# A change to a kernel

A Trainium2 kernel in raw Bass for eight cores. Each change is traced through the code before it is run; then its result is given, and at the end why.

## The inputs

From the reference program:

~~~python
D_MODEL = 1024
BATCH = 1
SEQ = 512
DEPTH = 1
DEC_BATCH = 1
DEC_SEQ = 64
PAST_LEN = 128
CHUNK = 64
D_MIX = D_MODEL
D_A = D_MIX // 2
DK_A = 128
DV_A = 128
H_A = D_A // DV_A
A_CONV = 4
D_B = D_MIX // 4
B_BLOCKS = 4
B_BW = D_B // B_BLOCKS
B_CONV = 4
RG_C = 8.0
D_C = D_MIX - D_A - D_B
H_C = 4
DK_C = D_C // H_C
DV_C = D_C // H_C
N_MEM = 256
MEM_HEADS = 4
MEM_HEAD_DIM = D_MODEL // MEM_HEADS
D_FF = 2816
FFN_CONV = 3
RMS_EPS = 1e-6
IN_SIZES = (3 * D_A, D_A, H_A, H_A, D_B, D_B, H_C * DK_C, H_C * DK_C, D_C, D_C)
N_IN = sum(IN_SIZES)
kernel_name = "hybrid_gdn_rglru_hgrn2_stream_step"
~~~

The reference program's inputs, by name, type and shape, before any split over the cores:

~~~text
x_prompt: float32 [1, 512, 1024]
x_sample: float32 [1, 64, 1024]
cache_mem_k: float32 [1, 1, 256, 4, 256]
cache_mem_v: float32 [1, 1, 256, 4, 256]
state_a_conv: float32 [1, 1, 3, 1536]
state_a_S: float32 [1, 1, 4, 128, 128]
state_b_conv: float32 [1, 1, 3, 256]
state_b_h: float32 [1, 1, 256]
state_c_S: float32 [1, 1, 4, 64, 64]
state_ffn_conv: float32 [1, 1, 2, 5632]
mem_prompt: float32 [1, 256, 1024]
norm_mix: float32 [1, 1024]
w_in: float32 [1, 1024, 3592]
a_conv_w: float32 [1, 4, 1536]
a_A_log: float32 [1, 4]
a_dt_bias: float32 [1, 4]
a_norm: float32 [1, 128]
b_conv_w: float32 [1, 4, 256]
b_conv_b: float32 [1, 256]
b_w_r: float32 [1, 4, 64, 64]
b_b_r: float32 [1, 256]
b_w_i: float32 [1, 4, 64, 64]
b_b_i: float32 [1, 256]
b_lambda: float32 [1, 256]
c_lb_logits: float32 [1, 256]
c_norm: float32 [1, 64]
w_out: float32 [1, 1024, 1024]
norm_attn: float32 [1, 1024]
norm_mem: float32 [1, 1024]
w_q: float32 [1, 1024, 1024]
w_k: float32 [1, 1024, 1024]
w_v: float32 [1, 1024, 1024]
w_o: float32 [1, 1024, 1024]
norm_ffn: float32 [1, 1024]
w_up: float32 [1, 1024, 5632]
ffn_conv_w: float32 [1, 3, 5632]
ffn_conv_b: float32 [1, 5632]
w_down: float32 [1, 2816, 1024]
norm_final: float32 [1024]
~~~

## The kernel

This version passes the check below. Parts that the changes do not touch are left out, as marked.

~~~python
from contextlib import ExitStack
import concourse.bass as bass
from concourse import mybir
F32 = mybir.dt.float32
F32R = mybir.dt.float32r
U32 = mybir.dt.uint32
ALU = mybir.AluOpType
ACT = mybir.ActivationFunctionType
AX_X = mybir.AxisListType.X
CORES = 8
P = 128
D = 1024
KC = D // P
PROMPT = 512
SAMPLE = 64
L = PROMPT
TILES = L // P
OWN = TILES - 1
O0 = OWN * P
HALO = 2
KEEP = -(-PROMPT // (CORES - 1))
KEEP += KEEP % 2
W = KEEP + HALO
# ... lines 24 to 32 stand in the diff
N0 = L - N
FROM = N0 - O0
HEADS = 4
N_MEM = 256
D_FF = 2816
NF = D_FF // P
WIDE = 512
FB = D_FF // (WIDE // 2)
EPS = 1e-6
LEVELS = 7
class Steps:
    def __init__(self, sem, rounds):
        self.sem, self.value, self.made = sem, {}, 0
        for r, names in rounds:
            for name in names:
                assert (r, name) not in self.value, (r, name)
                self.value[(r, name)] = len(self.value) + 1
    def at(self, r, name):
        return self.sem, self.value[(r, name)]
    def did(self, r, name):
        self.made += 1
        assert self.value[(r, name)] == self.made, (r, name)
        return self.sem, 1
COL = {"mix": 0, "attn": 8, "ffn": 16, "mem": 24, "a_w": 32, "b_w": 80, "b_b": 88, "b_r": 90, "b_i": 92,
# ... lines 57 to 60 left out
OUTS = [("gates", 0)] + [("b_x", i) for i in range(2)] + [("k", i) for i in range(4)] + [("v", i) for i in range(4)]
# ... lines 62 to 65 left out
G_OF = {o: g for g, o in enumerate(OUTS)}
COLS = {kind: 2 * HEADS if kind == "gates" else P if kind in NARROW else 256 if kind == "c_g" else WIDE for kind, i in OUTS}
K_OF = {kind: min(KC, D // n) for kind, n in COLS.items()}
SLOTS = [(g, j) for g, (kind, i) in enumerate(OUTS) for j in range((NF if kind == "down" else KC) // K_OF[kind])]
FIRST_SLOT, LAST_SLOT = {}, {}
for _n, (_g, _j) in enumerate(SLOTS):
    FIRST_SLOT.setdefault(_g, _n)
    LAST_SLOT[_g] = _n
W_IN_COL = {"gates": 2048, "q": 0, "k": 512, "v": 1024, "z": 1536, "b_x": 2056, "bg_cq": 2312, "c_f": 2824,
            "c_i": 3080, "c_g": 3336}
RAW, HL = 4, 3
CONV = ("b_x", "k", "v")
CONV_BANK = 3
BLOCK_OF = {"k": 4, "v": 8}
ROWS_OF = {"q": N, "bg_cq": N, "z": N, "c_g": N, "w_out": W, "w_q": W, "w_o": W, "up": W, "down": W}
LATE = ("w_out", "w_q", "w_o", "up", "down")
FIRST_LATE = FIRST_SLOT[G_OF[("w_out", 0)]]
def splits(n):
    return OUTS[SLOTS[n][0]][0] in NARROW + ("w_k", "w_v")
SPLIT = [n for n in range(len(SLOTS)) if splits(n)]
NTH = {n: q for q, n in enumerate(SPLIT)}
SPLIT_BUFFER, SPLIT_BEFORE, SPLIT_AFTER, _last_use = {}, {}, {}, {}
for _n, _q in NTH.items():
    SPLIT_BUFFER[_n] = _q % HL
# ... lines 90 to 109 stand in the diff
_turn, _last = 0, {}
for _g, (_kind, _i) in enumerate(OUTS):
    if _kind in ("w_k", "w_v"):
        BANK[_g] = 0
        _used = (0, 1)
    elif _kind in ("q", "bg_cq", "z", "c_g"):
        BANK[_g] = int(_kind in ("bg_cq", "c_g"))
        TURN_BANK[_g] = 2
        _used = (BANK[_g],)
    elif _kind in LATE:
        BANK[_g] = _turn % 2
# ... lines 121 to 124 left out
        BANK[_g] = _i if _kind in ("c_f", "c_i") else _g % 3
# ... lines 126 to 137 left out
def mixer_tasks():
# ... lines 139 to 141 left out
    def task(name, items, pe, rest, after=(), behind=()):
# ... lines 143 to 146 left out
    for half in range(2):
        last = f"K{HALF * half + HALF - 1}"
        for ph in inverse_phases():
            pe, rest = {"c": (0, 2.4), "T5": (0.5, 1.0), "Y5": (0.5, 1.2), "T6": (1.0, 1.0), "Y6": (1.0, 1.0)}.get(ph, (0.9, 1.0 if ph[0] == "T" else 1.3))
# ... lines 151 to 153 left out
        own = int(c == OWN)
# ... lines 155 to 160 left out
    for c in range(TILES):
        for ph in hg_phases(c):
            pe, rest = {"v": (0.3, 1.2), "a0": (0.9, 0.1), "kd": (0, 2.0), "kdt": (0.3, 1.2), "o": (0.5 + 0.9 * (c == OWN), 2.0)}.get(
# ... lines 164 to 179 left out
MO_ORDER = (2, 0, 3, 1)
STEP_COST = {"w_k": 1.4, "w_v": 1.4, "c_g": 0.43, "c_i": 0.7}
def schedule():
    out = [("start",)]
    def parts(kind, i=0):
        g = G_OF[(kind, i)]
        got, low = [], []
        for n in range(FIRST_SLOT[g], LAST_SLOT[g] + 1):
            for k in range(K_OF[kind]):
                got += [("part", g, n, k)] + low
                low = []
            for m in [m for m in SPLIT if SPLIT_AFTER.get(m) == n]:
                if OUTS[SLOTS[m][0]][0] in ("w_k", "w_v"):
# ... lines 193 to 198 stand in the diff
    def turned(kind, i=0):
        g = G_OF[(kind, i)]
        return [("rows", g)], [("turn", g), ("post", g)]
    def period(kind, i, within, after):
        got = posted(kind, i)
        return got[:4] + within + got[4:] + after
    def posted(kind, i):
        got = parts(kind, i)
        n = max(n for n, x in enumerate(got) if x[0] == "part") + 1
        return got[:n] + [("post", G_OF[(kind, i)])] + got[n:]
    first, got = parts("gates"), posted("b_x", 0)
# ... lines 210 to 238 left out
    while tasks:
        able = [name for name, (items, pe, rest, after, behind) in tasks.items()
                if all(ready.get(x, now + 1) <= now for x in after) and all(x in ready for x in behind)]
        if able:
            items, pe, rest, after, behind = tasks.pop(able[0])
# ... lines 244 to 254 left out
    def cut(items, *at):
        got, n = [[]], 0
        for x in items:
            if len(got) <= len(at) and n == at[len(got) - 1] and x[0] == "part":
                got.append([])
            n += x[0] == "part"
            got[-1].append(x)
        return got
# ... lines 263 to 267 left out
    turn, post = turned("w_q", 0)[1]
    out += a + [turn] + b + [post, ("att", 0, "s"), ("att", 0, "exp")] + c + [("att", 0, "norm")] + d
    out += [("att", 0, "pt")] + e + turned("w_q", 1)[0] + [("att", 0, "pv0")]
    turn, post = turned("w_q", 1)[1]
    out += [turn, post, ("att", 0, "pv1"), ("att", 1, "s"), ("att", 1, "exp")]
    a, b, c, d = cut(parts("w_o", 0), 2, 3, 4)
    out += a + [("att", 1, "norm")] + b + [("att", 1, "pt")] + c + [("att", 1, "pv0"), ("att", 1, "pv1")] + d + [("res", 2, 0)]
    a, b = cut(parts("w_o", 1), 2)
# ... lines 276 to 286 stand in the diff
    assert len(set(parts_of)) == len(parts_of) and sorted(parts_of, key=lambda x: x[1:3]) == sorted(parts_of)
    assert [x[1] for x in out if x[0] == "w" and x[2] == x[3] - 1] == SPLIT
    return out
LN_SCALE = -2.4260151319598084
def build(nc, x, cache_mem_k, cache_mem_v, state_a_conv, state_a_S, c_state, x_own, mem_prompt, mem_cols, b_w_diag, params,
# ... lines 292 to 294 left out
    with ctx:
        def sb(name, shape, dt=F32, into=ctx):
            return into.enter_context(nc.sbuf_tensor("t_" + name, shape, dt))
        def sem(name):
            return ctx.enter_context(nc.semaphore(name))
        x_pk = sb("x_pk", [P, 2, PACK])
        raw = sb("raw", [P, RAW, KC * P])
        ident = sb("ident", [P, P])
        ones = sb("ones", [P, P])
        half_ones = sb("half_ones", [P, P])
        upto_m = sb("upto_m", [P, P])
        lev = sb("lev", [P, LEVELS, P])
# ... lines 307 to 318 stand in the diff
        NS = sb("NS", [P, L])
        SQ = sb("SQ", [P, 2, L])
# ... lines 321 to 340 left out
        ckT = sb("ckT", [P, 2, L], into=mix_ctx)
# ... lines 342 to 352 left out
        hK = sb("hK", [P, 2, P], into=mix_ctx)
# ... lines 354 to 357 left out
        hQ, att = (xbT[:, i, :].rearrange("p (a b i) -> p a b i", a=2, b=2) for i in range(2))
# ... lines 359 to 366 left out
        late_ctx = ExitStack()
# ... lines 368 to 375 left out
        rows_f = sb("rows_f", [P, 2, PACK], into=late_ctx)
        f_tail = sb("f_tail", [P, FB, 4, HALO], into=late_ctx)
        last_raw = sb("last_raw", [P, LAST_RAW, KC * P], into=late_ctx)
# ... lines 379 to 385 stand in the diff
        pg = [ctx.enter_context(nc.psum_tensor(f"pg{i}", [P, 2, 512], F32)) for i in range(2)]
        pm = ctx.enter_context(nc.psum_tensor("pm", [P, 4, 512], F32))
        A, B, C, DD = (pm[:, i, :] for i in range(4))
# ... lines 389 to 395 left out
        def bank(b):
            return pg[b // 2][:, b % 2, :]
# ... lines 398 to 401 left out
        def hg_bank(l):
            return pg[1][:, 1, :] if l % 2 else DD
# ... lines 404 to 412 left out
        def q32(b):
            return slice(32 * b, 32 * b + 32)
# ... lines 415 to 420 left out
        def over(m, h):
            return m.unsqueeze(1).to_broadcast([m.shape[0], h, m.shape[1]])
# ... lines 423 to 428 left out
        def operand(kind, kk):
            if kind in LATE:
                return {"w_out": mixT, "w_o": qT, "down": F}.get(kind, xw)[:, kk, :]
# ... lines 432 to 439 stand in the diff
            i = BUFFER[n]
            return raw[:, i, :] if i < RAW else more_raw[:, i - RAW, :] if i < RAW + MORE_RAW else last_raw[:, i - RAW - MORE_RAW, :]
# ... lines 442 to 461 left out
        def by_k(ap, kind):
            return ap[:, 0:K_OF[kind] * COLS[kind]].rearrange("p (k n) -> p k n", k=K_OF[kind])
# ... lines 464 to 479 left out
        slot_done = sem("slot_done")
# ... lines 481 to 488 left out
        for kind in ("k", "v", "b_x"):
# ... lines 490 to 492 left out
        for kind in ("gates", "w_q", "bg_cq", "z", "c_g"):
            after_dve[kind] = ["evac"]
        for kind in ("w_k", "w_v"):
# ... lines 496 to 511 left out
        final_pool = Steps(sem("final_pool"), [(0, ["w"])])
# ... lines 513 to 528 left out
        def own(c, names):
            return names if c == OWN else []
# ... lines 531 to 557 left out
        hg_pe = Steps(sem("hg_pe"), [(c, ["v"] + own(c, [f"A{l}" for l in range(LEVELS + 1)]) + ["kd"] + own(c, ["o"]) + ["S"]
                                      + own(c, ["ss"])) for c in range(TILES)])
        hg_dve = Steps(sem("hg_dve"), [(c, own(c, ["q0", "dk1", "dq1"] + [
            x for l in range(1, LEVELS + 1) for x in [f"qa{l}", f"qb{l}", f"att{l - 1}"] + (
                [f"dk{l + 1}", f"dq{l + 1}"] if l < LEVELS else [f"att{l}"])]) + [
# ... lines 563 to 569 stand in the diff
        mem_act = Steps(sem("mem_act"), [(0, ["sq0", "sq1", "ln", "exp"])] + [(1 + k, ["col"]) for k in range(KC)])
        mems_act = Steps(sem("mems_act"), [(x, ["hi"]) for x in range(4)])
# ... lines 572 to 574 left out
        at_pe = Steps(sem("at_pe"), [(h, ["s", "t", "pv0", "pv1"]) for h in range(2)])
        at_dve = Steps(sem("at_dve"), [(h, ["max", "nmax", "rec", "norm", "o0", "o1"]) for h in range(2)])
# ... lines 577 to 583 stand in the diff
                for c in (2 * n, 2 * n + 1) if n < 2 else ():
                    sp.dma_start(x_nat[:, c, :], x[c * P:(c + 1) * P, :]).then_inc(x_loaded[c], 16)
# ... lines 586 to 589 left out
                if n == 5:
                    sp.dma_start(keepT[:], keep).then_inc(keep_loaded, 16)
                    sp.dma_start(keep_col[:], keep_rows).then_inc(keep_loaded, 16)
                    sp.dma_start(keep_win[:], keep_own).then_inc(keep_loaded, 16)
                    sp.dma_start(nat[:], mem_prompt.rearrange("(c p) d -> p c d", p=P)).then_inc(mem_loaded, 16)
                    sp.dma_start(memT[:], mem_cols).then_inc(mem_loaded, 16)
                if n == 7:
                    sp.dma_start(x_pk[:], x_own).then_inc(own_loaded, 16)
# ... lines 598 to 600 left out
                if n in (9, 10):
                    to, src, loaded = ((Kn, cache_mem_k, keys_loaded), (Vn, cache_mem_v, values_loaded))[n - 9]
# ... lines 603 to 623 left out
        def _(pe):
            def mm(out, lhsT, rhs, start=True, stop=True, within=False):
                return pe.matmul(out, lhsT, rhs, start=start, stop=stop, skip_group_check=within)
            def part(g, n, k):
# ... lines 628 to 667 left out
                elif kind in ("w_k", "w_v"):
                    if begins and kind == "w_k" and i == 0:
                        pe.wait_ge(*mems_pool.at(3, "lo"))
                    for t in range(2):
                        if begins and g > G_WK:
                            pe.wait_ge(*post_dve.at(PREV[g], f"evac{t}"))
                        mh, ml = (m[:, kk, t * P:(t + 1) * P] for m in (MH, ML))
                        mm(bank(t), mh, wh, begins, False)
                        mm(bank(t), mh, wl, False, False)
# ... lines 677 to 689 stand in the diff
                if kind in turned_kinds:
                    return rows_act.at(g, "rows")
# ... lines 692 to 696 left out
            def turn(g):
                kind, i = OUTS[g]
                pe.wait_ge(*rows_act.at(g, "rows"))
                if kind == "q":
                    pe.wait_ge(own_loaded, 16 * 2)
                    pe.wait_ge(const_ready, CONSTS)
                if kind == "bg_cq":
                    pe.wait_ge(*tap_dve.at(0, "tap3"))
                if kind == "z":
                    pe.wait_ge(*post_dve.at(G_OF[("bg_cq", 0)], "evac"))
                if kind == "up" and i >= 2:
                    pe.wait_ge(*post_dve.at(g - 2, "val2"))
# ... lines 709 to 716 stand in the diff
                    c = slice(j * P, (j + 1) * P)
                    if kind == "q":
                        q = mm(to[:, j * P:j * P + N], rows_q[0:N + PRE, c], turn_q[0:N + PRE, :])
# ... lines 720 to 722 left out
                    else:
                        q = pe.transpose(to[:, j * P:j * P + N], rows_m[0:N, c], ident[0:N, 0:N])
                q.then_inc(*turn_pe.did(g, "t"))
            def xt(s, b):
# ... lines 727 to 741 stand in the diff
                    pe.wait_ge(const_ready, EARLY_CONSTS)
                pe.wait_ge(x_loaded[c], 16)
# ... lines 744 to 748 left out
            def gate_rows(part):
                if part == 0:
# ... lines 751 to 753 left out
                    q.then_inc(*gate_pe.did(0, "turn"))
# ... lines 755 to 847 left out
            def gdn(c, p, ph):
# ... lines 849 to 884 left out
                elif ph == "o":
# ... lines 886 to 893 left out
                    each(lo, lambda h: T(KD_TMP[c % 2])[:, h, :], lambda h: T(7)[:, h, :]).then_inc(*did(c, "S"))
                elif ph == "ss":
                    pe.wait_ge(*dve.at(c, "S"))
                    pe.wait_ge(*act_.at(c, "osq"))
                    mm(lo, ones[:], T(8)).then_inc(*did(c, "ss"))
            def hg(c, ph):
# ... lines 900 to 902 left out
                if ph == "v":
                    pe.wait_ge(*post_act.at(G_OF[("c_i", 1)], "evac"))
# ... lines 905 to 908 left out
                    for i in range(2):
                        q = pe.transpose(d2[:, i, :], cvT[:, i, tile], ident[:])
# ... lines 911 to 917 stand in the diff
                    if l > 1:
                        pe.wait_ge(*hg_dve.at(c, f"att{l - 2}"))
# ... lines 920 to 926 stand in the diff
                    pe.wait_ge(*(hg_dve.at(c, f"att{LEVELS}") if c == OWN else hg_act.at(c, "v1")))
                    for i in range(2):
                        q = pe.transpose(d2[:, i, :], hK[:, i, :], ident[:])
                    q.then_inc(*hg_pe.did(c, "kd"))
                elif ph == "o":
                    pe.wait_ge(*hg_act.at(c, "kdt"))
                    if c == OWN:
                        pe.wait_ge(*hg_pool.at(c, "qe"))
# ... lines 935 to 939 left out
                        q.then_inc(*hg_pe.did(c, "o"))
# ... lines 941 to 948 left out
            def mix_out():
# ... lines 950 to 953 left out
            def kt(j):
# ... lines 955 to 966 left out
            def attention(h, ph):
# ... lines 968 to 983 left out
                elif ph in ("pv0", "pv1"):
# ... lines 985 to 988 left out
                    for d in range(2):
                        j = 4 * h + 2 * x + d
                        for t in range(2):
# ... lines 992 to 998 stand in the diff
        @block.vector
        def _(v):
# ... lines 1001 to 1004 left out
            def pasts():
                v.wait_ge(par_loaded, 16)
                for x, n, at in (("a", 12, 0), ("b", 2, 12)):
                    st = col(x + "_st", 0, PRE * n).rearrange("p (t n) -> p t n", t=PRE)
                    out, term = (past[:, i, :, at:at + n] for i in range(2))
                    for j in range(PRE):
                        w = over(col(x + "_w", j * n, n), PRE - j)
                        if j:
                            v.tensor_tensor(term[:, 0:PRE - j], st[:, j:PRE], w, ALU.mult).then_inc(*past_dve.did(x, f"m{j}"))
                            settle(past_dve)
                            v.tensor_tensor(out[:, 0:PRE - j], out[:, 0:PRE - j], term[:, 0:PRE - j], ALU.add).then_inc(*past_dve.did(x, f"j{j}"))
# ... lines 1016 to 1018 left out
            def x_(c):
# ... lines 1020 to 1027 left out
            def post(g):
# ... lines 1029 to 1035 left out
                if kind in ("w_k", "w_v"):
                    v.wait_ge(*mem_act.at(0, "exp"))
                    v.wait_ge(*((keys_loaded if kind == "w_k" else values_loaded), 16))
                    to, m = (Kn if kind == "w_k" else Vn), slice(i * WIDE, (i + 1) * WIDE)
# ... lines 1040 to 1074 left out
            def turned(g, kind, i):
                v.wait_ge(*turn_pe.at(g, "t"))
                pre = heads(turn_bank(g))
                if kind == "w_q":
                    if i == 0:
                        v.wait_ge(*mo_act.at(0, "st"))
                    v.tensor_copy(qT[:, 4 * i:4 * i + 4, :], by_rows(turn_bank(g))).then_inc(*post_dve.did(g, "evac"))
                elif kind == "bg_cq":
                    v.wait_ge(const_ready, CONSTS)
                    v.tensor_copy(cqT[:, :, FROM:P], pre[:, 2:4, 0:N])
                    v.tensor_copy(gateT[:], pre[:, 0:2, 0:N]).then_inc(*post_dve.did(g, "evac"))
                elif kind in ("z", "c_g"):
                    at, to = (0, zT) if kind == "z" else (HEADS * N, cgT)
                    if kind == "z":
                        v.wait_ge(*rgy_dve.at(0, "y"))
                    v.wait_ge(*turn_pe.at(G_OF[("c_g", 0)], "t"))
                    v.tensor_copy(to[:], turn_bank(g)[:, at:at + to.shape[1] * N].rearrange("p (h i) -> p h i", i=N)).then_inc(*post_dve.did(g, "evac"))
                else:
                    pre = by_rows(turn_bank(g))
                    at = slice(INJ - W0 - HALO, INJ - W0)
                    st = col("f_st", 8 * i, 8).rearrange("p (q t) -> p q t", q=4)
                    v.tensor_tensor(pre[:, :, at], pre[:, :, at], st, ALU.add).then_inc(*post_dve.did(g, "state"))
                    v.tensor_copy(f_tail[:, i], pre[:, :, W - HALO:W]).then_inc(*post_dve.did(g, "tail"))
                    settle(post_dve)
                    for half, acc in ((0, ug), (1, uv)):
                        for j in range(3):
                            if j:
                                settle(post_dve)
                            for b in range(2):
                                ch = half * NF + 2 * i + b
                                o, x_ = acc[:, i % 2, b, :], pre[:, 2 * half + b, j:j + KEEP]
                                c = (COL["f_w"], COL["f_w"] + 44, COL["f_w2"])[j] + ch
                                w = par[:, c:c + 1]
                                if j:
                                    q = v.scalar_tensor_tensor(o, x_, w, o, ALU.mult, ALU.add)
                                else:
                                    q = v.tensor_scalar(o, x_, w, col("f_b", ch), ALU.mult, ALU.add)
                            q.then_inc(*post_dve.did(g, ("gate", "val")[half] + str(j)))
                    v.wait_ge(*post_act.at(g, "silu"))
                    settle(post_dve)
                    v.tensor_tensor(F[:, 2 * i:2 * i + 2, HALO:W], ug[:, i % 2], uv[:, i % 2], ALU.mult).then_inc(*post_dve.did(g, "prod"))
            def tap(g, j):
# ... lines 1117 to 1120 left out
                for b in range(4):
                    o, x_, w = qT4[:, b, WIN:P], pre[:, b, N - W - PRE + j:N - PRE + j], par[:, COL["a_w"] + 12 * j + b:COL["a_w"] + 12 * j + b + 1]
# ... lines 1123 to 1130 left out
            def xt(s, b):
# ... lines 1132 to 1134 left out
                else:
                    v.wait_ge(slot_done, LAST_SLOT[G_WQ + 1] + 1)
# ... lines 1137 to 1139 left out
            def rstd(s):
# ... lines 1141 to 1144 left out
                if s == 2:
                    v.wait_ge(*rstd_dve.at(s, "rec"))
                    v.tensor_tensor(r, r, keep_win[:], ALU.mult).then_inc(*rstd_dve.did(s, "keep"))
# ... lines 1148 to 1156 stand in the diff
            def by_tile(ap):
                return ap.rearrange("p (c h) -> p c h", h=4)
            def gate_rows(part):
                if part == 0:
                    v.wait_ge(*gate_pe.at(0, "turn"))
# ... lines 1162 to 1165 left out
                    v.tensor_tensor(of_tile, both[:, :, 1, :], of_tile, ALU.add).then_inc(*gate_dve.did(0, "rows"))
# ... lines 1167 to 1189 left out
                    v.tensor_tensor(gv_(6), gv_(5), gv_(2), ALU.subtract).then_inc(*gate_dve.did(0, "kd"))
# ... lines 1191 to 1246 left out
                v.tensor_copy(h_own[:, i, :], rg_tmp(i)[:, N0:L]).then_inc(*rg_dve.did(3 + i, "own"))
# ... lines 1248 to 1342 left out
                def did(r, name):
                    return gdn_dve[p].did(r, name)
# ... lines 1345 to 1351 left out
                    v.tensor_tensor(T(KD_TMP[c % 2]), half_of(C, 0), cols(gv[:, 6, g2], P), ALU.mult).then_inc(*did(f"R{c}", "kd"))
# ... lines 1353 to 1385 left out
                def parts(ap, s):
                    return ap.rearrange("p i (b h r) -> p i b h r", h=2, r=s)
# ... lines 1388 to 1476 left out
        def _(act):
            def f(out, in_, fn, **kw):
                return act.activation(out, in_, fn, **kw)
# ... lines 1480 to 1499 left out
            def split(k):
                act.wait_ge(*feed_pe.at(0, f"x{k}"))
                act.wait_ge(mix_loaded, 16)
                f(XH[:, k, :], x_bank(k), ACT.Identity, scale=col("mix", k)).then_inc(*feed_act.did(0, f"hi{k}"))
            def x_(c):
                act.wait_ge(x_loaded[c], 16)
                r = rstd_tok[:, c:c + 1]
                f(tmp[:, 2 * c:2 * c + 2, :].rearrange("p a b -> p (a b)"), x_nat[:, c, :], ACT.Square, accum_out=r).then_inc(*norm_act.did(c, "sq"))
                act.wait_ge(*norm_act.at(c, "sq"))
                f(r, r, ACT.Sqrt, bias=EPS, scale=1.0 / D).then_inc(*norm_act.did(c, "sqrt"))
            def rows(g):
                kind, i = OUTS[g]
                act.wait_ge(slot_done, LAST_SLOT[g] + 1)
                if kind in LATE:
                    s = 1 if kind == "w_q" else 2
# ... lines 1515 to 1523 stand in the diff
                if kind in ("z", "c_g"):
                    act.wait_ge(*turn_pe.at(G_OF[("bg_cq" if kind == "z" else "z", 0)], "t"))
                to = rows_q if kind == "q" else rows_m
                f(to[0:nt, 0:COLS[kind]], bank(BANK[g])[0:nt, 0:COLS[kind]], ACT.Copy).then_inc(*rows_act.did(g, "rows"))
                if kind == "q":
                    act.wait_ge(*rows_act.at(g, "rows"))
                    act.dma_start(a_conv_out[:, 0:WIDE], rows_q[N - PRE:N, :]).then_inc(stored, 16)
            def post(g):
                kind, i = OUTS[g]
                if kind in CONV:
                    act.wait_ge(slot_done, LAST_SLOT[g] + 1)
# ... lines 1535 to 1538 left out
                    f(tails[:, at:at + 2 * step + 1:step], bank(BANK[g])[:, L - PRE:L], ACT.Copy).then_inc(*post_act.did(g, "tail"))
# ... lines 1540 to 1547 left out
                if kind in ("bg_cq", "z", "c_g"):
# ... lines 1549 to 1552 left out
                    else:
                        to = zT if kind == "z" else cgT
                        f(to[:], to[:], ACT.Silu).then_inc(*post_act.did(g, "silu"))
                if kind == "up":
                    act.wait_ge(*post_dve.at(g, "gate2"))
                    f(ug[:, i % 2], ug[:, i % 2], ACT.Silu).then_inc(*post_act.did(g, "silu"))
            def res(s, b):
# ... lines 1560 to 1573 stand in the diff
                    return
                f(r, total, ACT.Ln, bias=EPS, scale=1.0 / D).then_inc(*rstd_act.did(s, "ln"))
                act.wait_ge(*rstd_act.at(s, "ln"))
                f(r, r, ACT.Exp, scale=-0.5).then_inc(*rstd_act.did(s, "exp"))
# ... lines 1578 to 1586 stand in the diff
            def exps():
                act.wait_ge(par_loaded, 16)
                f(small[:, 44:48], col("row8", 0, 4), ACT.Exp).then_inc(*gate_act.did(0, "eA"))
                act.wait_ge(*rg_dve.at(0, "abs"))
                f(small[:, 50:52], small[:, 50:52], ACT.Exp, scale=-1.0).then_inc(*rg_act.did(0, "exp"))
                act.wait_ge(*hgp_dve.at(0, "e0"))
                f(small[:, 56:58], small[:, 56:58], ACT.Exp).then_inc(*hgp_act.did(0, "e"))
            def silu(g):
                kind, i = OUTS[g]
                act.wait_ge(*post_dve.at(g, "tap3"))
                to = kvT[:, BLOCK_OF[kind] - 4 + i, :]
                f(to, to, ACT.Silu).then_inc(*silu_act.did(g, "silu"))
            def gate_rows(part):
                if part == 0:
                    act.wait_ge(*gate_dve.at(0, "neg"))
                    f(gv_(4), gv_(4), ACT.Exp, scale=-1.0).then_inc(*gate_act.did(0, "exp"))
# ... lines 1603 to 1814 left out
        def _(pool):
            made = [0]
            def link(ins):
                ins.then_inc(const_ready, 1)
                made[0] += 1
                pool.wait_ge(const_ready, made[0])
# ... lines 1821 to 1864 left out
            def levels():
                link(pool.memset(lev[:], 0.0))
                for l in range(LEVELS):
# ... lines 1868 to 1871 left out
                    link(select(w, ALU.is_ge, 0.0, 0, [[-2 * s, nb], [0, s]], 1))
                    link(select(w, ALU.is_ge, 0.0, s - 1, [[2 * s, nb], [0, s]], -1))
# ... lines 1874 to 1879 stand in the diff
                if part == 2:
                    pool.wait_ge(keep_loaded, 16 * 3)
# ... lines 1882 to 1887 left out
            def own():
                pool.wait_ge(*feed_dve.at(0, f"lo{KC - 1}"))
                pool.tensor_tensor(XO[:], XH[:, :, N0:L].bitcast(F32), XL[:, :, N0:L].bitcast(F32), ALU.add).then_inc(*own_pool.did(0, "own"))
            def post(g):
                kind, i = OUTS[g]
                if kind in ("w_k", "w_v") and i == 1:
                    pool.wait_ge(*post_dve.at(g, "evac1"))
                    to, src = ((mem_k_out, Kn) if kind == "w_k" else (mem_v_out, Vn))
# ... lines 1896 to 1905 left out
            def late():
# ... lines 1907 to 1915 left out
            def inv(half, ph):
# ... lines 1917 to 1924 left out
                elif ph[0] == "T" and int(ph[1:]) + 1 < SMALL:
                    l = int(ph[1:])
                    if l > 1:
                        pool.wait_ge(*inv_pe[half].at(0, f"T{l - 1}"))
# ... lines 1929 to 1934 left out
            def hg(c, ph):
                tile = slice(c * P, (c + 1) * P)
                D_ = lambda name: hg_pool.did(c, name)
# ... lines 1938 to 1945 stand in the diff
                    def first(ap):
                        return ap.rearrange("p i (b h r) -> p i b h r", h=2, r=s)[:, :, :, 0, :]
                    pool.wait_ge(*hg_act.at(c, f"E{l}"))
                    pool.wait_ge(*hg_pe.at(c, f"A{l - 1}"))
                    pool.tensor_tensor(first(hK[:]), first(ckT[:, :, tile]), first(hE[:]), ALU.mult).then_inc(*D_(f"k{l}"))
                elif ph == "kd":
                    pool.wait_ge(*hg_act.at(c, "ek1"))
                    if c == OWN:
                        pool.wait_ge(*hg_pe.at(c, f"A{LEVELS}"))
                    pool.tensor_tensor(hK[:], ckT[:, :, tile], hE[:], ALU.mult).then_inc(*D_("kd"))
                elif ph == "kdt" and c == OWN:
                    pool.wait_ge(*hg_act.at(c, "eq"))
                    pool.tensor_tensor(hE[:], cqT[:], hE[:], ALU.mult).then_inc(*D_("qe"))
# ... lines 1959 to 1965 stand in the diff
                if what in handlers:
                    handlers[what](*args)
_STATES = ['cache_mem_k', 'cache_mem_v', 'state_a_conv', 'state_a_S', 'state_b_conv', 'state_b_h', 'state_c_S', 'state_ffn_conv']
_FLAT = {'cache_mem_k': (N_MEM, D), 'cache_mem_v': (N_MEM, D), 'mem_prompt': (N_MEM, D), 'state_a_S': (HEADS, P, P),
# ... lines 1970 to 1972 left out
_OUTS = [(P, 2 * PACK), (N_MEM, D), (N_MEM, D), (3, 1536), (HEADS, P, P), (3, 256), (256,), (HEADS, 64, 64), (P, FB * 4 * HALO)]
# ... lines 1974 to 1979 left out
def _ffn_packed(np, rows):
    return rows.reshape(HALO, 2, FB, 2, P).transpose(2, 1, 3, 0, 4)
# ... lines 1982 to 1992 stand in the diff
                    ("a_w", given["a_conv_w"]), ("b_w", given["b_conv_w"]), ("b_b", given["b_conv_b"]), ("b_r", given["b_b_r"]),
                    ("b_i", given["b_b_i"]), ("lam", given["b_lambda"]), ("lb", given["c_lb_logits"]), ("b_h", given["state_b_h"]),
# ... lines 1995 to 2002 left out
def _packed(np, given):
    out = np.zeros((len(SLOTS), P, KC * P), np.float32)
    for n, (g, j) in enumerate(SLOTS):
        kind, i = OUTS[g]
        nk, nc_ = K_OF[kind], COLS[kind]
        k0 = MO_ORDER[j] * nk if kind == "w_out" else j * nk
        w = given["w_in" if kind in W_IN_COL else {"up": "w_up", "down": "w_down"}.get(kind, kind)][0]
        rows = w[k0 * P:(k0 + nk) * P]
        if kind == "up":
            half = nc_ // 2
            rows = np.concatenate([rows[:, i * half:(i + 1) * half], rows[:, D_FF + i * half:D_FF + (i + 1) * half]], axis=1)
        else:
            c0 = W_IN_COL.get(kind, 0) + i * nc_
            rows = rows[:, c0:c0 + nc_]
        out[n, :, 0:nk * nc_] = rows.reshape(nk, P, nc_).transpose(1, 0, 2).reshape(P, nk * nc_)
    return out
def kernel(**inputs):
# ... lines 2020 to 2023 left out
    given = {k: _np.ascontiguousarray(v) for k, v in inputs.items()}
    given = {k: v.reshape(_FLAT.get(k, v.shape)) for k, v in given.items()}
# ... lines 2026 to 2029 left out
    for c in range(CORES):
# ... lines 2031 to 2034 left out
        keep = _np.concatenate([_np.zeros(L - n, xp.dtype), _np.ones(n, xp.dtype)])
        own = dict(given)
# ... lines 2037 to 2043 left out
        own["b_w_diag"] = _np.stack([_diag(_np, own["b_w_r"][0]), _diag(_np, own["b_w_i"][0])], axis=1)
        own["c_state"] = _diag(_np, own["state_c_S"])
# ... lines 2046 to 2056 stand in the diff
    for name, a in cores[0].items():
        args.append(nc.dram_tensor(name, a.shape, _mybir.dt.from_np(a.dtype), kind="ExternalInput").ap())
    for i, shape in enumerate(_OUTS):
        args.append(nc.dram_tensor(f"out_{i}_dram", shape, _mybir.dt.float32, kind="ExternalOutput").ap())
    build(nc, *args)
    r = _run(nc, cores, core_ids=list(range(CORES)))
    got = [[res[f"out_{i}_dram"] for i in range(len(_OUTS))] for res in r.results]
    for g in got:
        g[0], g[8] = _unpacked_rows(_np, g[0])[HALO:W], _ffn_rows(_np, g[8])
    rows = [got[c][0][max(0, KEEP - last[c]):] for c in range(sample_core)]
# ... lines 2067 to 2072 left out
~~~

## The check

Each version is built for the chip and then run in the instruction-level simulator with its race detector on. The run must end, and the outputs must be finite and agree with the reference within bounds. A version can fail by a data race, a semaphore race, a deadlock, NaN or inf, wrong values, a read of memory that it has not written, or a refusal by the build. The simulator fills memory that was never written with NaN and refuses most reads of bytes that still belong to an earlier tile. The race detector takes semaphore waits and drains, with what follows from them, as order. Queue order serves between TensorE's matmuls and transposes, except in the row-tile case below; on another engine it does not order a compute instruction's write after an earlier compute instruction's read, whatever the distance. It also counts as data races, when nothing orders them, two engines on one PSUM bank and 32-partition quadrant, reads included; two matmuls from different row tiles of one tiling mode into one bank and quadrant; and two Pool instructions in which different Q7 cores both read or both write the same 16 partitions, the cores being counted from each operand's start partition. A wait on an engine's compute instruction covers its earlier compute instructions. Most reads of SBUF or PSUM bytes last written under another tensor's name are refused, padding included.

## Change 1, to the kernel above

~~~diff
--- before.py
+++ after.py
@@ -24,9 +24,9 @@
 W0 = L - W
 WIN = W0 - O0
 B32 = P // 32
-ROW_BLOCKS = -(-W // 32)
-WP = 32 * ROW_BLOCKS
-PACK = ROW_BLOCKS * P
+TOP, REST = 64, 32
+WP = TOP + REST
+PACK_A, PACK = 2 * P, 3 * P
 INJ = L - SAMPLE
 PRE = 3
 N = W + PRE + 1
@@ -90,20 +90,20 @@
     SPLIT_BEFORE[_n] = _last_use.get(SPLIT_BUFFER[_n])
     _last_use[SPLIT_BUFFER[_n]] = _n
     if _q >= HL:
-        SPLIT_AFTER[_n] = max([SPLIT_BEFORE[_n]] * (SPLIT_BEFORE[_n] is not None) + [_n - RAW])
-OVER_XL, OVER_W, LAST_RAW = 4, 2 * HL, 14
+        SPLIT_AFTER[_n] = max([SPLIT_BEFORE[_n]] * (SPLIT_BEFORE[_n] is not None) + [_n - (RAW if _n < FIRST_SLOT[G_OF[("w_k", 0)]] else HL)])
+OVER_XL, OVER_W, LAST_RAW = 4, 2 * HL, 13
 MORE_RAW = OVER_XL + OVER_W
+FIRST_MEM = FIRST_SLOT[G_OF[("w_k", 0)]]
+assert (FIRST_LATE - FIRST_MEM) % (RAW + OVER_XL) == 0
 BUFFER, USED_BEFORE, _last_use = {}, {}, {}
 for _n in range(len(SLOTS)):
-    _r = (_n - FIRST_LATE) % (RAW + MORE_RAW + LAST_RAW)
-    if _n < FIRST_LATE:
+    _m = (_n - FIRST_MEM) % (RAW + OVER_XL) if _n < FIRST_LATE else (_n - FIRST_LATE) % (RAW + MORE_RAW + LAST_RAW)
+    if _n < FIRST_MEM:
         BUFFER[_n] = _n % RAW
-    elif _r < OVER_XL:
-        BUFFER[_n] = RAW + _r
-    elif _r < OVER_XL + RAW:
-        BUFFER[_n] = (FIRST_LATE + _r) % RAW
+    elif _m < OVER_XL:
+        BUFFER[_n] = RAW + _m
     else:
-        BUFFER[_n] = _r
+        BUFFER[_n] = (FIRST_MEM + _m) % RAW if _m < OVER_XL + RAW else _m
     USED_BEFORE[_n] = _last_use.get(BUFFER[_n])
     _last_use[BUFFER[_n]] = _n
 BANK, TURN_BANK, PREV = {}, {}, {}
@@ -193,6 +193,8 @@
                     low += [(x, m, piece, 2) for piece in range(2) for x in ("w", "low")]
                 else:
                     got += [("w", m, 0, 1), ("low", m, 0, 1)]
+            if kind in LATE and ((n - FIRST_SLOT[g]) % 4 == 3 or n == LAST_SLOT[g]):
+                got.append(("rest", g, n - (n - FIRST_SLOT[g]) % 4, n))
         return got + low
     def narrow(kind, i):
         return posted(kind, i) if kind in NARROW else parts(kind, i) + [("post", G_OF[(kind, i)])]
@@ -276,11 +278,12 @@
     out += a + [("xt", 2, 0)] + b + [("res", 2, 1)]
     late = [("xt", 2, 1), ("rstd", 2)]
     for i in range(FB):
-        a, b = cut(parts("up", i), 3)
-        out += a + late + b + turned("up", i)[0]
+        got = parts("up", i)
+        out += got[:-1] + late + got[-1:] + turned("up", i)[0]
         late = turned("up", i)[1]
-    a, b, c = cut(parts("down", 0), 3, 6)
-    out += a + late[:1] + b + late[1:] + c
+    got = parts("down", 0)
+    n = [x[0] for x in got].index("rest")
+    out += got[:n] + late + got[n:]
     a, b, c = cut(parts("down", 1), 4, NF - 4)
     out += a + [("res", 3, 0)] + b + [("last",)] + c + [("res", 3, 1), ("rstd", 3), ("finish",)]
     parts_of = [x for x in out if x[0] == "part"]
@@ -307,12 +310,13 @@
         lev32 = sb("lev32", [P, SMALL, 32])
         ident32 = sb("ident32", [P, 32])
         same32 = sb("same32", [P, P])
+        same64 = sb("same64", [P, P])
         turn_q = sb("turn_q", [P, N])
-        rstd_col = sb("rstd_col", [P, 4, ROW_BLOCKS])
-        ssq = sb("ssq", [P, 4, 2, ROW_BLOCKS])
+        rstd_col = sb("rstd_col", [P, 4, 2])
+        ssq = sb("ssq", [P, 4, 2, 2])
         warm = sb("warm", [P, 1])
         rstd_tok = sb("rstd_tok", [P, TILES])
-        keep_win = sb("keep_win", [P, ROW_BLOCKS])
+        keep_win = sb("keep_win", [P, 2])
         par = sb("par", [P, PARS])
         keepT = sb("keepT", [P, L])
         keep_col = sb("keep_col", [P, TILES])
@@ -379,7 +383,7 @@
         rows_a = sb("rows_a", [P, 2, PACK], into=late_ctx)
         ug = sb("ug", [P, 2, 2, KEEP], into=late_ctx)
         uv = sb("uv", [P, 2, 2, KEEP], into=late_ctx)
-        w_final = sb("w_final", [P, 2, P], into=late_ctx)
+        w_final = sb("w_final", [P, 2, PACK], into=late_ctx)
         yrow = sb("yrow", [P, 2, PACK], into=late_ctx)
         st_rows = sb("st_rows", [P, P], into=late_ctx)
         late_ctx.close()
@@ -432,8 +436,11 @@
             return XO[:, kk, :]
         def packed(ap):
             return ap.rearrange("p (r c) -> p r c", c=P)
+        PART = (slice(0, PACK_A), slice(PACK_A, PACK))
         def by_rows(ap):
             return ap[:, 0:4 * WP].rearrange("p (q t) -> p q t", t=WP)
+        def turned_to(ap, r):
+            return by_rows(ap)[:, r::2, 0:TOP] if r < 2 else by_rows(ap)[:, :, TOP:WP]
         def turn_bank(g):
             return bank(TURN_BANK[g])
         def buffer(n):
@@ -563,7 +570,7 @@
             "S00", "S10", "S01", "S11"] + before_own(c, ["in"]) + own(c, ["on"])) for c in range(TILES)])
         hg_act = Steps(sem("hg_act"), [(c, ["v0", "v1"] + own(c, [f"E{l}" for l in range(1, LEVELS + 1)]) + ["ek0", "ek1"]
                                         + own(c, ["eq"]) + ["eb", "kdt"] + own(c, ["o", "osq", "ln", "exp"])) for c in range(TILES)])
-        hg_pool = Steps(sem("hg_pool"), [(c, own(c, ["k0"] + [f"k{l}" for l in range(1, LEVELS + 1)]) + ["kd"] + own(c, ["qe"]))
+        hg_pool = Steps(sem("hg_pool"), [(c, own(c, [f"k{l}" for l in range(1, LEVELS + 1)]) + ["kd"] + own(c, ["qe"]))
                                          for c in range(TILES)])
         mo_pe = Steps(sem("mo_pe"), [(0, ["st"])])
         mo_act = Steps(sem("mo_act"), [(0, ["st"])])
@@ -577,7 +584,7 @@
         at_act = Steps(sem("at_act"), [(h, ["exp0", "exp1", "pt"]) for h in range(2)])
         block = ctx.enter_context(nc.Block())
         STATES, ALL_STORES = 4, 1 + 5 + 1 + 2
-        EARLY_CONSTS, ZEROS, CONSTS, STATE_READY, LATE_READY = 7, 12, 49, 16 * 2, 16
+        EARLY_CONSTS, ZEROS, CONSTS, STATE_READY, LATE_READY = 7, 12, 51, 16 * 2, 16
         @block.sync
         def _(sp):
             for n in range(len(SLOTS)):
@@ -677,13 +684,22 @@
                         q = mm(bank(t), ml, wh, False, ends)
                 elif kind in LATE:
                     x_, w = operand(kind, kk), by_k(buffer(n), kind)[:, k, :]
-                    for r in range(ROW_BLOCKS):
-                        for j in range(4):
-                            o = bank(BANK[g])[q32(j), P * r:P * r + P]
-                            q = mm(o, x_[:, q32(r)], w[:, P * j:P * j + P], begins and r == 0, ends, within=r > 0)
+                    for h in range(2):
+                        mm(bank(BANK[g])[TOP * h:TOP * h + TOP, 0:PACK_A], x_[:, 0:TOP], w[:, PACK_A * h:PACK_A * h + PACK_A], begins, ends)
+                    return
                 else:
                     q = mm(bank(BANK[g])[0:ROWS_OF[kind], 0:COLS[kind]], operand(kind, kk), by_k(buffer(n), kind)[:, k, :], begins, ends)
                 if k == K_OF[kind] - 1:
+                    q.then_inc(slot_done, 1)
+            def rest(g, n0, n1):
+                kind, i = OUTS[g]
+                for n in range(n0, n1 + 1):
+                    for k in range(K_OF[kind]):
+                        kk = K_OF[kind] * (MO_ORDER[n - FIRST_SLOT[g]] if kind == "w_out" else n - FIRST_SLOT[g]) + k
+                        x_, w = operand(kind, kk), by_k(buffer(n), kind)[:, k, :]
+                        for j in range(B32):
+                            q = mm(bank(BANK[g])[q32(j), PART[1]], x_[:, TOP:WP], w[:, P * j:P * j + P], False,
+                                   n == LAST_SLOT[g] and k == K_OF[kind] - 1, within=True)
                     q.then_inc(slot_done, 1)
             def freed(g, b):
                 kind, i = OUTS[g]
@@ -709,8 +725,8 @@
                 to = turn_bank(g)
                 if kind in LATE:
                     rows = packed((rows_a if kind == "w_q" else rows_f)[:, i % 2, :])
-                    for r in range(ROW_BLOCKS):
-                        q = pe.transpose(by_rows(to)[:, :, q32(r)], rows[:, r, :], ident[:])
+                    for r in range(3):
+                        q = pe.transpose(turned_to(to, r), rows[:, r, :], ident[:])
                     q.then_inc(*turn_pe.did(g, "t"))
                     return
                 for j in range(COLS[kind] // P):
@@ -727,15 +743,16 @@
                 pe.wait_ge(*res_dve.at(s, f"add{b}"))
                 if s == 1 and b == 0:
                     pe.wait_ge(*mo_act.at(0, "st"))
-                for r in range(ROW_BLOCKS):
-                    q = pe.transpose(by_rows(pm[:, b, :])[:, :, q32(r)], packed(x_pk[:, b, :])[:, r, :], ident[:])
+                for r in range(3):
+                    q = pe.transpose(turned_to(pm[:, b, :], r), packed(x_pk[:, b, :])[:, r, :], ident[:])
                 q.then_inc(*xt_pe.did(s, f"t{b}"))
             def rstd(s):
                 if s < 3:
                     pe.wait_ge(*xt_dve.at(s, "xw1"))
                 pe.wait_ge(*res_act.at(s, "sq1"))
-                for b in range(2):
-                    q = mm(pm[:, 1, PACK:PACK + ROW_BLOCKS], same32[:], ssq[:, s, b, :], b == 0, b == 1)
+                for x, same in enumerate((same64, same32)):
+                    for b in range(2):
+                        q = mm(pm[:, 1, PACK + x:PACK + x + 1], same[:], ssq[:, s, b, x:x + 1], b == 0, b == 1)
                 q.then_inc(*rstd_pe.did(s, "sum"))
             def x_(c):
                 if c == 0:
@@ -911,7 +928,8 @@
                     q.then_inc(*hg_pe.did(c, "v"))
                 elif ph[0] == "a":
                     l = int(ph[1:])
-                    pe.wait_ge(*hg_pool.at(c, f"k{l}"))
+                    if l:
+                        pe.wait_ge(*hg_pool.at(c, f"k{l}"))
                     pe.wait_ge(*hg_dve.at(c, f"qb{l}" if l else "q0"))
                     if l == 1:
                         pe.wait_ge(*inv_dve[1].at(0, "y6"))
@@ -920,7 +938,7 @@
                     elif l == 0:
                         pe.wait_ge(*hg_act.at(c, "v1"))
                     for i in range(2):
-                        q = mm(hg_bank(l).rearrange("p (a b i) -> p a b i", a=2, b=2)[:, i, :, :], hK[:, i, :], hQ[:, i, :, :])
+                        q = mm(hg_bank(l).rearrange("p (a b i) -> p a b i", a=2, b=2)[:, i, :, :], hK[:, i, :] if l else ckT[:, i, tile], hQ[:, i, :, :])
                     q.then_inc(*hg_pe.did(c, f"A{l}"))
                 elif ph == "kdt":
                     pe.wait_ge(*hg_pool.at(c, "kd"))
@@ -992,7 +1010,7 @@
                             q = mm((DD, C)[x][:, d * P:d * P + W], Vn[:, t, j * P:(j + 1) * P], PT[:, 2 * x + t, :], t == 0, t == 1)
                     q.then_inc(*at_pe.did(h, ph))
             handlers = {"x": x_, "part": part, "gate_rows": gate_rows, "l2": l2, "rg": rg, "gda": gda, "inv": inv, "gdn": gdn,
-                        "hg": hg, "mix_out": mix_out, "kt": kt, "att": attention, "turn": turn, "xt": xt, "rstd": rstd}
+                        "hg": hg, "mix_out": mix_out, "kt": kt, "att": attention, "turn": turn, "xt": xt, "rstd": rstd, "rest": rest}
             for what, *args in SCHED:
                 if what in handlers:
                     handlers[what](*args)
@@ -1148,9 +1166,9 @@
             def finish():
                 v.wait_ge(*rstd_dve.at(3, "rec"))
                 v.wait_ge(late_loaded, LATE_READY)
-                for r in range(ROW_BLOCKS):
-                    q = v.scalar_tensor_tensor(packed(yrow[:, 1, :])[:, r, :], packed(x_pk[:, 1, :])[:, r, :], rstd_col[:, 3, r:r + 1],
-                                               w_final[:, 1, :], ALU.mult, ALU.mult)
+                for x in range(2):
+                    y, of, w = (ap[:, 1, PART[x]] for ap in (yrow, x_pk, w_final))
+                    q = v.scalar_tensor_tensor(y, of, rstd_col[:, 3, x:x + 1], w, ALU.mult, ALU.mult)
                 q.then_inc(*rstd_dve.did(3, "y1"))
             def gv_(r):
                 return gv[:, r, :]
@@ -1515,9 +1533,9 @@
                     act.wait_ge(*(rstd_act.at(1, "exp") if s == 1 else rstd_dve.at(2, "keep")))
                     if kind == "up" and i >= 2:
                         act.wait_ge(*turn_pe.at(g - 2, "t"))
-                    to, of = (packed(ap) for ap in ((rows_a if kind == "w_q" else rows_f)[:, i % 2, :], bank(BANK[g])[:, 0:PACK]))
-                    for r in range(ROW_BLOCKS):
-                        q = f(to[:, r, :], of[:, r, :], ACT.Identity, scale=rstd_col[:, s, r:r + 1])
+                    to, of = (rows_a if kind == "w_q" else rows_f)[:, i % 2, :], bank(BANK[g])
+                    for x in range(2):
+                        q = f(to[:, PART[x]], of[:, PART[x]], ACT.Identity, scale=rstd_col[:, s, x:x + 1])
                     q.then_inc(*rows_act.did(g, "rows"))
                     return
                 nt = ROWS_OF[kind]
@@ -1560,14 +1578,14 @@
                 act.wait_ge(*res_dve.at(s, f"add{b}"))
                 if s == 1:
                     act.wait_ge(*mo_act.at(0, "st"))
-                for r in range(ROW_BLOCKS):
-                    q = f(packed(yrow[:, b, :])[:, r, :], packed(x_pk[:, b, :])[:, r, :], ACT.Square, accum_out=ssq[:, s, b, r:r + 1])
+                for x in range(2):
+                    q = f(yrow[:, b, PART[x]], x_pk[:, b, PART[x]], ACT.Square, accum_out=ssq[:, s, b, x:x + 1])
                 q.then_inc(*res_act.did(s, f"sq{b}"))
             def last():
                 act.wait_ge(*res_act.at(3, "sq0"))
                 f(warm[:], ssq[:, 3, 0, 0:1], ACT.Sqrt)
             def rstd(s):
-                r, total = rstd_col[:, s, :], pm[:, 1, PACK:PACK + ROW_BLOCKS]
+                r, total = rstd_col[:, s, :], pm[:, 1, PACK:PACK + 2]
                 act.wait_ge(*rstd_pe.at(s, "sum"))
                 if s > 1:
                     f(r, total, ACT.Sqrt, bias=EPS, scale=1.0 / D).then_inc(*rstd_act.did(s, "sqrt"))
@@ -1578,9 +1596,9 @@
             def finish():
                 act.wait_ge(*rstd_dve.at(3, "rec"))
                 act.wait_ge(*final_pool.at(0, "w"))
-                for r in range(ROW_BLOCKS):
-                    y = packed(yrow[:, 0, :])[:, r, :]
-                    q = f(y, y, ACT.Identity, scale=rstd_col[:, 3, r:r + 1])
+                for x in range(2):
+                    y = yrow[:, 0, PART[x]]
+                    q = f(y, y, ACT.Identity, scale=rstd_col[:, 3, x:x + 1])
                 q.then_inc(*rstd_act.did(3, "y0"))
             def gv_(r):
                 return gv[:, r, :]
@@ -1874,6 +1892,8 @@
                 for b in range(B32):
                     link(pool.tensor_scalar(lev32[q32(b)], lev[q32(b), 0:SMALL, q32(b)], 1.0, None, ALU.mult))
                     link(pool.tensor_scalar(ident32[q32(b)], ident[q32(b), q32(b)], 1.0, None, ALU.mult))
+                for h in range(2):
+                    link(pool.tensor_tensor(same64[:, TOP * h:TOP * h + TOP], ident[:, 0:TOP], ident[:, TOP:P], ALU.add))
                 link(pool.tensor_scalar(heads(same32[:]), over(ident32[:], B32), 1.0, None, ALU.mult))
                 assert made[0] == CONSTS, made[0]
             def rg(part):
@@ -1938,8 +1958,6 @@
                 if ph == "v" and c == OWN:
                     pool.wait_ge(*l2_pe.at(3, "ss"))
                     pool.memset(mixT[:, :, W:WP], 0.0).then_inc(*mix_pool.did(0, "pad"))
-                    pool.wait_ge(*hg_pe.at(c - 1, "S"))
-                    pool.tensor_scalar(hK[:], ckT[:, :, tile], 1.0, 1.0, ALU.mult, ALU.mult).then_inc(*D_("k0"))
                 elif ph[0] == "b":
                     l = int(ph[1:])
                     s = 1 << (l - 1)
@@ -1959,7 +1977,7 @@
             def last():
                 pool.wait_ge(*res_act.at(3, "sq0"))
                 pool.wait_ge(late_loaded, LATE_READY)
-                pool.tensor_tensor(packed(yrow[:, 0, :]), packed(x_pk[:, 0, :]), over(w_final[:, 0, :], ROW_BLOCKS), ALU.mult).then_inc(*final_pool.did(0, "w"))
+                pool.tensor_tensor(yrow[:, 0, :], x_pk[:, 0, :], w_final[:, 0, :], ALU.mult).then_inc(*final_pool.did(0, "w"))
             handlers = {"last": last, "start": start, "consts": consts, "post": post,
                         "store_states": store_states, "own": own, "rg": rg, "gda": gda, "inv": inv, "gdn": gdn, "hg": hg, "low": split_low, "mem_split": mem_split, "late": late}
             for what, *args in SCHED:
@@ -1982,11 +2000,16 @@
 def _ffn_rows(np, cols):
     return cols.reshape(P, FB, 2, 2, HALO).transpose(4, 2, 1, 3, 0).reshape(HALO, 2 * D_FF)
 def _packed_rows(np, rows):
-    out = np.zeros((WP, rows.shape[1]), np.float32)
-    out[0:rows.shape[0]] = rows
-    return out.reshape(ROW_BLOCKS, 32, 2, B32, P).transpose(3, 1, 2, 0, 4).reshape(P, 2, PACK)
+    x = np.zeros((WP, rows.shape[1]), np.float32)
+    x[0:rows.shape[0]] = rows
+    top = x[0:TOP].reshape(TOP, 2, 2, PACK_A).transpose(2, 0, 1, 3).reshape(P, 2, PACK_A)
+    rest = x[TOP:].reshape(REST, 2, B32, P).transpose(2, 0, 1, 3).reshape(P, 2, P)
+    return np.concatenate([top, rest], axis=2)
 def _unpacked_rows(np, packed):
-    return packed.reshape(B32, 32, 2, ROW_BLOCKS, P).transpose(3, 1, 2, 0, 4).reshape(WP, D)
+    x = packed.reshape(P, 2, PACK)
+    top = x[:, :, 0:PACK_A].reshape(2, TOP, 2, PACK_A).transpose(1, 2, 0, 3).reshape(TOP, D)
+    rest = x[:, :, PACK_A:].reshape(B32, REST, 2, P).transpose(1, 2, 0, 3).reshape(REST, D)
+    return np.concatenate([top, rest])
 def _params(np, given):
     out = np.zeros((P, PARS), np.float32)
     for name, v in (("mix", given["norm_mix"]), ("attn", given["norm_attn"]), ("ffn", given["norm_ffn"]), ("mem", given["norm_mem"]),
@@ -2046,11 +2069,10 @@
         own["params"] = _params(_np, own)
         own["weights"] = weights
         own["x_own"] = _packed_rows(_np, own["x"][W0:])
-        final = _packed_rows(_np, _np.broadcast_to(given["norm_final"], (W, D)))
-        own["final_rows"] = final[:, :, 0:P]
+        own["final_rows"] = _packed_rows(_np, _np.broadcast_to(given["norm_final"], (W, D)))
         own["keep"] = _np.broadcast_to(keep, (P, L))
         own["keep_rows"] = keep.reshape(TILES, P).T
-        own["keep_own"] = _np.tile(_np.pad(keep[W0:], (0, WP - W)).reshape(ROW_BLOCKS, 32).T, (B32, 1))
+        own["keep_own"] = _packed_rows(_np, _np.broadcast_to(keep[W0:, None], (W, D)))[:, 0, 0:PACK:PACK_A]
         cores.append({f"in_{k}_dram": _np.ascontiguousarray(own[k]) for k in _ORDER})
     nc = _bacc.Bacc("TRN2", target_bir_lowering=False, num_devices=CORES)
     args = []
~~~

### Trace

1. The hunks, in order.
- Constants: `TOP, REST = 64, 32`, so `WP` = 96, `PACK_A` = 256, `PACK` = 384.
- `SPLIT_AFTER` uses `HL` from w_k on; `LAST_RAW` goes 14→13; raw slots rotate over 8 buffers from `FIRST_MEM`.
- `parts` adds `("rest", g, n0, n)` for late kinds, after each fourth slot and the last one.
- The up/down schedule puts `late` just before a `rest`.
- SBUF: `same64`, two-column `rstd_col`, `ssq`, `keep_win`; wider `w_final`.
- New helpers `PART` and `turned_to`; `k0` dropped from `hg_pool`; CONSTS 49→51.
- PE: late `part` makes two 64-row matmuls; `rest` makes four 32-row ones and raises `slot_done`; turn, xt, rstd, hg "a" and the handlers change.
- DVE, ACT and Pool row loops become two pieces; `same64` is built; the `k0` write goes.
- Host packing, `final_rows` and `keep_own` follow.

2. Sizes. `KEEP` = ceil(512/7) = 74, `W` = 76, `N` = 80. The old `ROW_BLOCKS` was 3, so `WP` = 96 and `PACK` = 384 are unchanged. `w_final` grows from 256 to 768 floats, +2048 bytes. `same64` adds 512 bytes, and one raw buffer fewer frees 4096 bytes in the late area. `same64` lies outside that area, and the small column tensors shrink. Growth is small; no sum is made here.

3. Buffers. w_k and w_v have `K_OF` = 2, hence 4 slots per output and 16 over four outputs. If they directly precede w_out (the order lines are left out), 16 % 8 = 0 and the assert holds. In the late phase the cycle is 4+10+13 = 27 slots. A rest group holds at most 4 slots unreleased, so 23 others can still be loaded. Can delayed `slot_done` starve the loads? No: a group of 4 needs only its own 4 loads, and those reuse slots 27 earlier.

4. PSUM accumulation. The first part, kk = 0, writes `bank[64h:64h+64, 0:256]` with start. By the Trainium skill's PSUM page, `first_mm` clears the bank's bits over the written quadrants: h=0 clears quadrants 0 and 1, h=1 clears 2 and 3. The first `rest` writes columns 256:384 with start False, finds clear bits and overwrites; later ones add. No second start occurs inside the group. Every operand has 128 contraction rows, so no two row tiles are involved. Output starts 0, 64 and 32j are legal. Closed.

5. Layout. Partition 64h+t, column 128r+c of the top piece is feature 256h+128r+c, chunk 2h+r. `by_rows(ap)[:, r::2, 0:TOP]` selects chunks r and r+2: agreed. The rest piece, partition 32j+t, is chunk j and goes to `[:, :, 64:96]`. `_packed_rows` transposes to (half, token, b, column), and `_unpacked_rows` inverts it. `keep_own` takes columns 0 and 256, giving [P,2].

6. Statistics. `ident[:,0:64]+ident[:,64:128]` has a one where p % 64 = m; repeated twice it sums the two feature halves. `same32` sums four quarters. Each column of `pm[:, 1, 384:386]` gets its own start then stop. The second start clears bits but not the finished first column. Two new links take 49 to 51. Pool reads and writes SBUF only. Closed.

7. Does removing `k0` lose an order? `a0` now reads `ckT` directly and does not touch `hK`. The first own-tile `hK` write is `k1`, after `hg_pe.at(c, "A0")`. A0 follows S of tile c-1 on the PE queue, whose matmuls complete in order, so that wait covers the old readers. `a0` still waits `q0` and `v1`. The writer of `ckT` is on left-out lines, but the removed Pool copy waited on PE instructions only for it, which queue before A0. Closed as far as printed.

8. The up schedule:
`late = [("xt", 2, 1), ("rstd", 2)]`
`got = parts("up", i)`
`out += got[:-1] + late + got[-1:] + turned("up", i)[0]`
For i = 0 the kind "up" has `COLS` = 512, `K_OF` = 2 and 8/2 = 4 slots. `got` is part (s,0), part (s,1) for four slots, then one rest, since offset 3 is also the last slot. `low` is empty, because splits are over. So `got[:-1]` is all 8 parts, kk = 0..7, and only then come `xt(2,1)` and `rstd(2)`. The old code had `cut(parts("up", i), 3)`: kk 0, 1, 2, then `xt(2,1)` and `rstd(2)`, then kk 3..7.

9. Who makes `xw[:, 4:8, :]` for s = 2? `operand` returns `xw` for "up". PE `xt(s, b)` transposes `x_pk[:, b, :]`, which holds features 512b..512b+511, i.e. chunks 4b..4b+3, into `pm[:, b, :]`. DVE then writes the result, and its step is named `xw1` for b = 1 (`pe.wait_ge(*xt_dve.at(s, "xw1"))` in `rstd`). Hence kk = 4..7 depend on the DVE step `xw1` of s = 2, which depends on PE's `xt_pe` `t1` for s = 2.

10. Run on the PE queue: xt(2,0), further w_o parts, up part kk 0..3 on the `xw0` data, then kk = 4. If `part` waits for `xw1` there, DVE is waiting for `xt_pe` `t1`, whose transpose stands behind kk = 4..7 on the same in-order PE. Nothing else can raise it, so the wait never ends. Is that wait in `part`? Lines 628 to 667 are left out. kk = 0 must wait for `xw0` somewhere in `part`, since no printed PE handler waits on it. For kk = 4 the old `rstd(2)` also waited on `xw1`; a separate wait in `part` is likely but unseen. If it is absent, kk 4..7 read the previous `xw` of stage 1: wrong values. Either way up 0 is broken.

11. Does a later trip repeat this? For i = 1, `late` is `turn, post` of up 0, which feeds F and `f_tail` and not the parts of up 1, so that placement is harmless. In down 0, `late` stands after 8 parts, kk 0..7, while F chunks 20 and 21 from up 10 are needed only at slot 10. Harmless. In w_o the rest closes the last cut before `("res", 2, 0)`, so `slot_done` arrives in time.

12. `finish` and `last`: `yrow`, `x_pk` and `w_final` now match in [P, 384], and `final_rows` is packed fully. Closed.

13. Ranking. The layout, accumulation and constants hold. The certain fault is the order of `xt(2,1)` behind up 0's kk = 4..7. With the wait those parts need on `xw1`, PE and DVE wait on each other. Reading stale `xw` is the alternative if the wait came only from `rstd`. The forecast is a deadlock in the first up projection.

Verdict before the run: it deadlocks (chance of passing: 4 in 100).

### Result

The version deadlocked.

~~~text
DeadlockException: Deadlock detected!
simulate(): machine quiescent with 22 timeline(s) still parked — deadlock:
  Core 0: PE waits for DVE, DVE waits for PE.
  Core 0: PE is stuck at I-2538 (Matmult, kernel.py:633): xt_dve (Sem164) is 3 and must be >= 4. DVE I-4283 (TensorTensor, kernel.py:1156) would add 1, but comes 1 instruction after I-4282, where DVE is stuck.
  Core 0: DVE is stuck at I-4282 (EventSemaphore, just before kernel.py:1156): xt_pe (Sem163) is 3 and must be >= 4. PE I-2553 (Matmult, kernel.py:747) would add 1, but comes 11 instructions after I-2538, where PE is stuck.
  Core 0: SP is stuck at I-262 (DMACopy, kernel.py:621): slot_done (Sem147) is 69 and must be >= 70. PE I-2567 (Matmult, kernel.py:633) would add 1, but comes 24 instructions after I-2538, where PE is stuck; 65 more instructions would add to it.
  Core 0: ACT is stuck at I-5143 (Activation, kernel.py:1497): rstd_pe (Sem165) is 1 and must be >= 2. PE I-2559 (Matmult, kernel.py:633) would add 1, but comes 16 instructions after I-2538, where PE is stuck; 1 more inst
~~~

## Trying a fix

Steps 8 to 10 found this: PE, at kernel.py:633, waits for `xt_dve` 4, which is `xw1` of stage 2. DVE, before line 1156, waits for `xt_pe` 4, raised by PE's I-2553 behind it. `("xt", 2, 1)` must precede up 0's part kk = 4.

~~~diff
--- before.py
+++ after.py
@@ -277,7 +277,9 @@
     a, b = cut(parts("w_o", 1), 2)
     out += a + [("xt", 2, 0)] + b + [("res", 2, 1)]
-    late = [("xt", 2, 1), ("rstd", 2)]
+    late = [("rstd", 2)]
     for i in range(FB):
         got = parts("up", i)
+        if i == 0:
+            got[3:3] = [("xt", 2, 1)]
         out += got[:-1] + late + got[-1:] + turned("up", i)[0]
         late = turned("up", i)[1]
~~~

The transpose now follows kk = 0, 1, 2, as before the change, so DVE can make `xw1` before PE reaches kk = 4. `rstd(2)` stays before `rest` and still precedes the rows. No count or space total changes. What remains is a fault hidden behind the deadlock: the late accumulation, the 27-slot raw rotation or the delayed `slot_done`, whose left-out waits are unseen. The traced layout and bit rules hold, which favours a pass. Chance of passing: 84 in 100.

The patched version passed the check.

The run confirms that moving `("xt", 2, 1)` ahead of kk = 3 ends the deadlock; the patched version was not run on a chip. The patch cures the fault: the wait stays, and DVE can now meet it. Given up, in up 0 alone, is the placement of that transpose after all eight parts; `rstd(2)` and later trips stay just before `rest`. By the printed code, a place directly before kk = 4 would meet the same need; it was not run. No run tested the other hunks alone.

## Why change 1 failed

The rule comes from the code and the message: an operation that a wait needs must not be queued behind that wait on the same in-order engine. Before the change, `cut(parts("up", i), 3)` kept the transposes ahead of the parts that read chunks 4 to 7 of `xw`. A chip would hang too (not run): the Trainium skill's page on debugging hangs lists an unsatisfiable set of semaphore waits as a cause.

The trace in hindsight. Steps 8 to 10 decided it. Some details in the trace are false and do not touch the verdict. Step 4 calls the first part kk = 0, but `MO_ORDER` starts w_out at kk = 4. Step 3 says that the late loads reuse slots 27 earlier; in the first round the first eight late slots reuse buffers last used eight slots earlier. Step 1 gives Pool a row loop that becomes two pieces; Pool's `last` is one `tensor_tensor` before and after. Step 10 rested on a wait in left-out lines of `part`, called "likely but unseen"; the message shows PE halted on it. That settles its alternative, stale `xw` and wrong values: the wait exists, so this second fault is in neither version. Step 7's claim that A0 follows S of the earlier tile is backed by the printed `hg_pe` step list, whose order `did` asserts; step 3's slot adjacency rested on left-out lines. Step 11's finding that later trips are harmless is borne out, since the patched version keeps `late` just before `rest` in them and passed.

To carry over. When a schedule edit moves an item later on an engine, list what the instructions now ahead of it wait for, directly or through other engines, and check that none of it depends on the moved item. Check above all any trip in which the moved list differs, here the first.
